# A change to a kernel

A Trainium2 kernel in raw Bass. Each change is traced through the code before it is run; then its result is given, and at the end why.

## The inputs

From the reference program:

~~~python
D_MODEL = 1024
BATCH = 1
SEQ = 512
DEPTH = 1
MLSTM_HEADS = 4
MLSTM_HEAD_DIM = D_MODEL // 8
MLSTM_WIDTH = MLSTM_HEADS * MLSTM_HEAD_DIM
HGRN_HEADS = 4
HGRN_HEAD_DIM = D_MODEL // 8
HGRN_WIDTH = HGRN_HEADS * HGRN_HEAD_DIM
MIX_WIDTH = MLSTM_WIDTH + HGRN_WIDTH
CONV_WIDTH = 4
MLSTM_CHUNK = 64
HGRN_CHUNK = 16
D_FF = ((8 * D_MODEL // 3 + 255) // 256) * 256
FFN_RESIDUAL_WEIGHT = 0.5
EPS = 1e-6
N_MOD = 9
M_NEG = -1e30
PROJ_SPLITS = [MLSTM_WIDTH, MLSTM_WIDTH, MLSTM_WIDTH, MLSTM_WIDTH, 2 * MLSTM_HEADS,
               HGRN_WIDTH, HGRN_WIDTH, HGRN_WIDTH, HGRN_WIDTH]
PROJ_WIDTH = sum(PROJ_SPLITS)
PROJ_IDX = list(np.cumsum(PROJ_SPLITS)[:-1])
DEPTH_2 = 2
N_MIXERS = 2
D_FF_2 = 4 * D_MODEL
NORM_EPS = 1e-6
GLA_HEADS = 4
GLA_DK = D_MODEL // 2 // GLA_HEADS
GLA_DV = D_MODEL // GLA_HEADS
GLA_GATE_RANK = 16
GLA_TAU = 16.0
GLA_CHUNK = 64
GLA_IN = 2 * GLA_HEADS * GLA_DK + 2 * D_MODEL + GLA_GATE_RANK
DIFF_HEADS = 8
DIFF_DV = 2 * DIFF_DH
Q_BLOCK = 128
def setup_inputs(seed=0):
    out = dict(first_inputs(seed))
    for name, value in second_inputs(seed + 1).items():
        if name != "x":
            out[name + "_2"] = value
    return out
def setup_inputs(seed=0):
    import zlib
    import numpy as np
    out = dict(_drawn_inputs(seed))
    spreads = {}
    factors = {'ffn1_pre_g': 4.922,
     'ffn1_post_g': 6.568,
     'mix_pre_g': 2.886,
     'mix_post_g': 3.35,
     'mlstm_conv_b': 64.0,
     'mlstm_norm_g': 20.392,
     'hgrn_lb_logits': 2.69,
     'hgrn_norm_g': 4.793,
     'ffn2_pre_g': 5.425,
     'ffn2_post_g': 7.495,
     'gla_b_a_2': 4.99,
     'gla_b_r_2': 8.0,
     'gla_norm_g_2': 5.782,
     'diff_lambda_2': 2.817,
     'diff_subln_g_2': 6.263}
    for name, (base, spread) in spreads.items():
        noise = np.random.default_rng([zlib.crc32(name.encode()), seed]).standard_normal(out[name].shape)
        drawn = base * np.exp(spread * noise) if base else spread * noise
        out[name] = __import__('jax').numpy.asarray(drawn.astype(out[name].dtype))
    for name, factor in factors.items():
        out[name] = (out[name] * factor).astype(out[name].dtype)
    return out
~~~

## The kernel

This version passes the check below. Parts that the changes do not touch are left out, as marked.

~~~python
import math
from collections import deque
from contextlib import ExitStack
import numpy as np
import concourse.bass as bass
from concourse import mybir
S = 512
D = 1024
NT = D // 128
EPS = 1e-6
NRAW = 6
NW = 4
NTMP = 8
FFN_GROUPS = (8, 6, 8)
HALVED = {"gla": 3, "mlp0": 3, "diff": 3, "mlp1": 2}
# ... lines 16 to 49 left out
    at, out = 0, {}
# ... lines 51 to 82 left out
        self.make, self.sem, self.count, self.at, self.emptied = make, {}, {}, {}, {}
        self.rehearsal = True
    def begin(self):
        self.rehearsal, self.count = False, {}
    def up(self, kind, *key, bank=None):
        if kind not in self.sem:
            self.sem[kind] = self.make("s_" + kind)
        n = self.count[kind] = self.count.get(kind, 0) + 1
        if self.rehearsal:
            assert (kind, key) not in self.at, (kind, key)
            self.at[kind, key] = n
            if bank is not None:
                self.emptied[bank] = (kind, key)
        assert self.at[kind, key] == n, (kind, key)
        return self.sem[kind], 1
    def on(self, kind, *key):
        if self.rehearsal:
            return None, 1
        return self.sem[kind], self.at[kind, key]
class Banks:
# ... lines 103 to 106 left out
        self.turn, self.before = deque(range(len(self.tiles))), {}
# ... lines 108 to 111 left out
        before, self.before[b], self.of[key] = self.before.get(b), key, b
        return self.tiles[b], before
    def let_go(self, key):
        self.turn.append(self.of[key])
    def at(self, *key):
        return self.tiles[self.of.get(key, 0)]
# ... lines 118 to 122 left out
        self.engine, self.seen = engine, {}
    def wait_ge(self, sem, value):
        if sem is None:
            return
        if self.seen.get(sem.name, 0) < value:
            self.seen[sem.name] = value
            self.engine.wait_ge(sem, value)
class Rehearsal:
    def matmul(self, *operands, **settings):
        return self
# ... lines 133 to 147 left out
    lin, ada, marks = [], {}, {}
# ... lines 149 to 152 left out
    def add(name, tag, width=1024):
# ... lines 154 to 188 left out
    k.lin, k.stream = lin, stream
    k.home, k.before, at = [], [], 0
# ... lines 191 to 206 left out
class Engine:
    def __init__(self, k, e):
        self.k, self.e, self.w, self.sig, self.u, self.ahead = k, e, Once(e), k.sig, 0, deque()
    def count(self, tag):
        assert self.k.lin[self.u][2] == tag, (self.k.lin[self.u], tag)
        self.u += 1
        return self.u - 1
class Pe(Engine):
    def bank(self, *key, hold=False):
        tile, before = self.k.banks.take(key, hold)
# ... lines 217 to 223 stand in the diff
        out = self.bank("u", u, hold=hold)
        w.wait_ge(*sig.on("wlo", u))
# ... lines 226 to 233 stand in the diff
        c = slice(at + 128 * kt, at + 128 * kt + 128)
        wh, wl = k.whi[:, slot, c], k.wlo[:, slot, c]
        e.matmul(out, wh, xh, start=first, stop=False)
        e.matmul(out, wh, xl, start=False, stop=False)
        mm = e.matmul(out, wl, xh, start=False, stop=last)
        if last:
            mm.then_inc(*self.sig.up(kind, u))
    def quadrants(self, tag, st):
# ... lines 242 to 244 left out
        slot, times = k.slot("lin", u)
        w.wait_ge(k.s_raw[slot], 16 * times)
        for kt in range(NT):
# ... lines 248 to 252 left out
    def last_units(self, st, tag, x, ready, many):
        w, sig = self.w, self.sig
        us = [self.count(tag) for _ in range(many)]
        for t in range(2):
            for i, u in enumerate(us):
                out = half_of(self.bank("u" if t else "half", u), t)
                w.wait_ge(*sig.on("wlo", u))
                for kt in range(NT):
# ... lines 261 to 264 left out
                    xh, xl = x(kt)
                    w.wait_ge(*sig.on(*ready, kt))
                    self.three(out, u, kt, half_of(xh, t), half_of(xl, t), kt == 0, kt == 7, "lin" if t else "half")
    def first_units(self, tags, x, hi, before):
        w, sig, e, k = self.w, self.sig, self.e, self.k
        xh, xl, lo, st = x
        us = [self.count(tag) for tag in tags]
        outs = {u: self.bank("u", u) for u in us[0:2]}
        def high(kt, u, t):
            c, key = slice(128 * kt, 128 * kt + 128), (*st, kt) if t else (*st, kt, 0)
            w.wait_ge(*sig.on(hi, *key))
            w.wait_ge(*sig.on("wlo", u))
# ... lines 277 to 303 left out
        k, w, sig = self.k, self.w, self.sig
# ... lines 305 to 318 left out
    def pair(self, tags, x, hi, order=range(8), hook=None):
        w, sig, e, k = self.w, self.sig, self.e, self.k
        xh, xl, lo, st = x
        us = [self.count(tag) for tag in tags]
        outs = [self.bank("u", u) for u in us]
        order = list(order)
# ... lines 325 to 346 left out
    def tokens(self, tag, x):
        w, sig, e, k = self.w, self.sig, self.e, self.k
        xh, xl, lo, st = x
        outs = [self.bank("t", self.u, j) for j in range(4)]
        for kp in range(4):
            u = self.count(tag)
            w.wait_ge(*sig.on("wlo", u))
            for j in range(4):
                for k2 in range(2):
# ... lines 356 to 358 left out
                    wh, wl = k.whi[:, k.home[u][0], c], k.wlo[:, k.home[u][0], c]
# ... lines 360 to 365 left out
    def four(self, tags, x, hi, early, lag):
        w, sig, e, k = self.w, self.sig, self.e, self.k
        xh, xl, lo, st = x
# ... lines 369 to 403 left out
        w, sig, k = self.w, self.sig, self.k
# ... lines 405 to 408 left out
        for kt in range(NT):
# ... lines 410 to 422 left out
        out, before = self.k.banks.next()
        if before is not None and not self.sig.rehearsal:
            self.w.wait_ge(*self.sig.on(self.sig.emptied[before][0], *self.sig.emptied[before][1]))
        for _ in range(n):
            self.e.matmul(out[:, 0:256], self.k.ones, self.k.cst[:, 0:256], start=True, stop=True)
    def warm_cold(self, n):
        out, _ = self.k.banks.next()
        self.w.wait_ge(*self.sig.on("bias1", "ones"))
        for _ in range(n):
            self.e.matmul(out[:, 0:256], self.k.tm(7)[:, 0:128], self.k.tm(7)[:, 0:256], start=True, stop=True)
    def warm(self, n, wide=S):
        out, before = self.k.banks.next()
        self.w.wait_ge(self.k.s_cst, 16)
        if before is not None and not self.sig.rehearsal:
            self.w.wait_ge(*self.sig.on(self.sig.emptied[before][0], *self.sig.emptied[before][1]))
        for _ in range(n):
            self.e.matmul(out[:, 0:wide], self.k.ones, self.k.cst[:, 0:wide], start=True, stop=True)
    def column(self, out, col, sq, first, last, js=range(4)):
        for j in js:
            for p in (0, 32, 64, 96):
# ... lines 443 to 453 stand in the diff
        out = self.bank("rows", *key)
        for q, t in enumerate(tiles):
            mm = self.e.matmul(out[32 * q:32 * q + 32, :], k.ones[:, 0:32], k.tm(t)[:, 0:S], start=True, stop=True)
        mm.then_inc(*self.sig.up("rows", *key))
    def turned_rows(self, key, tile, sel, bank, hold=False):
# ... lines 459 to 466 left out
    def first_totals(self):
        k, w, sig = self.k, self.w, self.sig
        out = self.bank("S", "start")
        for n in range(4):
            w.wait_ge(*sig.on("sq", "start", n))
            self.wide_column(out, k.tm(n), n == 0, False)
        w.wait_ge(*sig.on("dsum", "start", 4))
# ... lines 474 to 495 stand in the diff
        self.spread(("R", st + "h"), k.rs, 4)
        self.warm(2)
    def spread(self, key, cols, col, step=1):
# ... lines 499 to 504 left out
    def root(self, st, warm=2):
# ... lines 506 to 511 left out
    def ffn(self, st, counts, gated):
        k = self.k
        y = (k.yhi, k.ylo, "ylo", (st,))
        def up(g):
            tag, n = f"{st}_up{g}", counts[g] * (2 if gated else 1)
            done = 0
            if g == 0:
                done = 4 if gated else 3
                if not gated:
                    self.first_units([tag] * 3, y, "yhi", {"mlp0": "gla", "mlp1": "diff"}[st])
                elif st == "ffn1":
                    self.first_four(tag, y, "yhi")
                    for i in range(2):
                        k.banks.let_go(("shift", i))
                else:
                    self.four([tag] * 4, y, "yhi", 3, 2)
            for _ in range(done, n):
                self.linear(tag, y)
# ... lines 530 to 537 stand in the diff
        for g in range(1, len(counts)):
            up(g)
            down(g - 1)
        down(len(counts) - 1)
        if gated:
            self.bridge(st)
    def first_four(self, tag, x, hi):
        w, sig, e, k = self.w, self.sig, self.e, self.k
        xh, xl, lo, st = x
        us = [self.count(tag) for _ in range(4)]
        outs = [self.bank("u", u) for u in us]
        def high(kt, i):
            w.wait_ge(*sig.on(hi, *st, kt))
            w.wait_ge(*sig.on("whi", us[i]))
            c = slice(128 * kt, 128 * kt + 128)
            e.matmul(outs[i], k.whi[:, k.home[us[i]][0], c], xh[:, kt, :], start=kt == 0, stop=False)
            w.wait_ge(*sig.on("wlo", us[i]))
            e.matmul(outs[i], k.wlo[:, k.home[us[i]][0], c], xh[:, kt, :], start=False, stop=False)
        def low(kt, i):
            w.wait_ge(*sig.on(lo, *st, kt))
# ... lines 558 to 561 left out
        for n, step in enumerate(FIRST_STEPS):
# ... lines 563 to 581 left out
        w, sig, e, k = self.w, self.sig, self.e, self.k
# ... lines 583 to 630 left out
        w, sig, e, k = self.w, self.sig, self.e, self.k
# ... lines 632 to 634 left out
        at = 0
# ... lines 636 to 643 left out
    def mix(self):
        w, sig, e, k = self.w, self.sig, self.e, self.k
# ... lines 646 to 653 left out
        for _ in range(3):
            self.linear("hf", y)
        for _ in range(4):
# ... lines 657 to 685 left out
        def weights(h):
# ... lines 687 to 742 left out
        self.linear("mo", y)
        self.turned_rows(("m",), k.tm(1)[:, 0:S], heads, ("mrow",))
        def mlstm_spreads():
            w.wait_ge(*sig.on("hroot", "m"))
            for h in range(4):
                self.spread(("mR", h), k.hs[1], h, 4)
# ... lines 749 to 756 stand in the diff
        y = (k.yhi, k.ylo, "ylo", ("gla",))
        self.four(["gq"] * 4, y, "yhi", 3, 2)
        self.quadrants("ga", "gla")
        first_key = self.linear("gk", y, hold=True)
# ... lines 761 to 766 left out
        for _ in range(3):
# ... lines 768 to 806 left out
        for _ in range(6 - HALVED["gla"]):
            self.linear("go", x)
        self.last_units("gla", "go", lambda kt: (k.yhi[:, kt, :], k.ylo[:, kt, :]), ("ylo", "glax"), HALVED["gla"])
    def diff(self):
        w, sig, e, k = self.w, self.sig, self.e, self.k
# ... lines 812 to 814 left out
        first = self.u - 4
        outs = {}
        def part(n, kt):
            u, last = first + n, 7 if n < 24 else 3
            st, at = ("diff", kt) if n < 24 else ("diffx", kt if n < 29 else kt + 4)
            xh, xl = k.x_in(st, at)
# ... lines 821 to 837 left out
        for n, kt in k.d_before[0:4]:
            part(n, kt)
        turn(2)
        for n, kt in k.d_before[4:]:
# ... lines 842 to 876 left out
        def spread(h):
            g, n, _ = k.dgroups[h]
# ... lines 879 to 903 left out
        for n, kt in k.d_parts[34]:
            part(n, kt)
        norm_columns(7)
        for n, kt in k.d_parts[35]:
            part(n, kt)
        spread(7)
        for n, kt in k.d_parts[36]:
# ... lines 911 to 934 left out
class Act(Engine):
# ... lines 936 to 938 left out
    def prep_to(self, u):
        k, w = self.k, self.w
        while self.ready <= min(u, len(k.lin) - 1):
            n = self.ready
            if k.lin[n][2] in QUADRANTS:
                self.ready += 1
                continue
            width = k.lin[n][3]
            slot, times = k.slot("lin", n)
            w.wait_ge(k.s_raw[slot], 16 * times)
            for old in k.before[n]:
                w.wait_ge(*self.sig.on("lin", old))
            home, at = k.home[n]
            self.e.activation(k.whi[:, home, at:at + width], k.raw[:, slot, 0:width],
                              k.ACT.Copy).then_inc(*self.sig.up("whi", n))
            self.ready += 1
# ... lines 955 to 975 left out
    def ready_root(self):
        self.w.wait_ge(self.k.s_near, 16)
        self.e.activation(self.k.stat[:, 16:17], self.k.eps, self.k.ACT.Sqrt)
# ... lines 979 to 984 left out
    def last_units(self, st, g, tag, nx=None, v_shift=None):
        k, w, sig, e = self.k, self.w, self.sig, self.e
        first = NT - HALVED[st]
        us = [self.count(tag) for _ in range(first, NT)]
        self.prep_to(us[-1])
        def squared(n, t):
            w.wait_ge(*sig.on("acc", st, g, n, t))
            w.wait_ge(*sig.on("sqadd", st, n - 3, *((t,) if n - 3 >= first else ())))
            self.square("sq", (st, n, t), half_of(k.tm(5 + (n - 1) % 3)[:, 0:S], t), half_of(k.h[:, n, :], t))
        def root(t):
            c = slice(2 * t, 2 * t + 2)
            w.wait_ge(*sig.on("tot", st, t))
            e.activation(k.rs[:, c], k.banks.at("S", st)[:, c], k.ACT.Sqrt, bias=k.eps, scale=1.0 / D).then_inc(
# ... lines 998 to 1027 left out
        high(7, 0)
        self.prep_to(us[-1] + 4)
        for n in range(NT):
# ... lines 1031 to 1042 stand in the diff
    def root(self, st):
        k = self.k
        self.w.wait_ge(*self.sig.on("tot", st))
        self.w.wait_ge(k.s_near, 16)
        self.e.activation(k.rs[:, 0:4], k.banks.at("S", st)[:, 0:S:128], k.ACT.Sqrt, bias=k.eps,
                          scale=1.0 / D).then_inc(*self.sig.up("rsq", st, bank=("S", st) if st != "start" else None))
    def rows_out(self, key, t):
        self.w.wait_ge(*self.sig.on("rows", *key))
        self.e.activation(self.k.tm(t)[:, 0:S], self.k.banks.at("rows", *key), self.k.ACT.Copy).then_inc(
# ... lines 1052 to 1056 left out
    def prenorm(self, st, sums, v_shift):
        k, w, sig = self.k, self.w, self.sig
# ... lines 1059 to 1061 left out
                              bias=k.mod[:, 8 * v_shift + n:8 * v_shift + n + 1]).then_inc(*sig.up("yfull", st, n))
        self.root(sums[:-1])
        self.prep_to(self.u + NW - 1)
# ... lines 1065 to 1070 stand in the diff
            self.e.activation(k.yhi[:, n, :], k.tm(n)[:, 0:S], k.ACT.Identity,
                              bias=k.mod[:, 8 * v_shift + n:8 * v_shift + n + 1]).then_inc(*sig.up("yhi", st, n))
            if st != "ffn2" and n > 1:
                whole(n - 2)
        if st != "ffn2":
            whole(6)
            whole(7)
    def first_norm(self):
        k, w, sig = self.k, self.w, self.sig
        def rows_out(p):
            w.wait_ge(*sig.on("rows", "shift", p))
            self.e.activation(k.first_shift[p][:, 0:256], k.banks.at("shift", p % 2)[:, 0:256], k.ACT.Copy).then_inc(
# ... lines 1083 to 1085 left out
        for n in range(NT):
# ... lines 1087 to 1095 left out
            w.wait_ge(*sig.on("scaled", "ffn1", n))
            w.wait_ge(*sig.on("mod0", n // 2))
            self.e.activation(k.yhi[:, n, :], k.tm(n)[:, 0:S], k.ACT.Identity,
                              bias=k.mod[:, n:n + 1]).then_inc(*sig.up("yhi", "ffn1", n))
            if n == 2:
                self.prep_to(2)
    def ffn(self, st, counts, gated):
        k, w, sig, e = self.k, self.w, self.sig, self.e
        fn = k.ACT.Silu if gated else k.ACT.Relu
        before = []
        def up(g):
            for i in range(counts[g]):
                tag, first = f"{st}_up{g}", (g, i) == (0, 0)
                if first:
                    self.four([tag] * 4)
                u = self.unit(tag)
                buf = k.tm(len(before) % 4)[:, 0:S]
                w.wait_ge(*sig.on("lin", u))
                if len(before) >= 4:
                    w.wait_ge(*sig.on("alo", *before[-4]))
                before.append((st, g, i))
                e.activation(buf, k.banks.at("u", u), fn).then_inc(*sig.up("hid", st, g, i, bank=("u", u)))
                if gated:
                    self.unit(tag)
                w.wait_ge(*sig.on("hid2", st, g, i))
                if g >= 2 and i == 0:
                    w.wait_ge(*sig.on("lin", k.last[f"{st}_dn{g - 2}"]))
                e.activation(k.ahi[st][g % 2][:, i, :], buf, k.ACT.Copy).then_inc(*sig.up("ahi", st, g, i))
# ... lines 1124 to 1136 stand in the diff
                    else:
                        self.square_end(st, n)
        up(0)
        for g in range(1, len(counts)):
            up(g)
            down(g - 1)
        down(len(counts) - 1)
    def to_y(self, st, n, src, *ready):
        self.w.wait_ge(*self.sig.on(*ready))
        hi, _ = self.k.x_in(st, n)
        self.e.activation(hi, d4(src) if len(hi.shape) == 3 else src, self.k.ACT.Copy).then_inc(
            *self.sig.up("yhi", st, n))
    def decay(self, st, bg):
        k, w, sig, e = self.k, self.w, self.sig, self.e
        bg()
        for n, hh in enumerate(k.levels[st]):
            for h in range(4):
# ... lines 1154 to 1167 left out
                elif hh == 64:
                    if st == "gla":
                        w.wait_ge(*sig.on("attd", st, h, -1))
                    e.activation(k.attd[st][0:64, h, :, 64:128], bank[0:64, 0:256].rearrange("p (j t) -> p j t", j=4),
                                 k.ACT.Copy).then_inc(*sig.up("atto", st, h, n, bank=("sc", st, h, n)))
                elif hh == 128:
                    e.activation(atto[:, h, 0:128], bank[:, 0:128], k.ACT.Copy)
                    e.activation(atto[:, h, 640:768], bank[:, 128:256], k.ACT.Copy).then_inc(
                        *sig.up("atto", st, h, n, bank=("sc", st, h, n)))
                else:
                    e.activation(atto[:, h, 128:640], bank, k.ACT.Copy).then_inc(
                        *sig.up("atto", st, h, n, bank=("sc", st, h, n)))
            bg()
    def mix(self):
        k, w, sig, e, F = self.k, self.w, self.sig, self.e, self.k.ACT
# ... lines 1183 to 1222 left out
        bank = k.banks.at("gsel")
# ... lines 1224 to 1259 left out
        def weights(h):
# ... lines 1261 to 1278 left out
        def outputs(h):
            w.wait_ge(*sig.on("mout", h))
            e.activation(k.mqk[:, h, :], k.banks.at("mo", h), F.Copy).then_inc(*sig.up("ho", "m", h, bank=("mo", h)))
# ... lines 1282 to 1303 left out
        w.wait_ge(*sig.on("lin", k.last["mo"]))
        for h in range(4):
            if h == 2:
                gate(self.count)
# ... lines 1308 to 1310 left out
        def mlstm_normed():
            for h in range(4):
                self.to_y("mixx", h, k.mo[:, h, :], "hn", "m", h)
# ... lines 1314 to 1322 stand in the diff
    def gla(self):
        k, w, sig, e, F = self.k, self.w, self.sig, self.e, self.k.ACT
        self.four(["gq"] * 4)
        for i in range(4):
            u = self.unit("gq")
            w.wait_ge(*sig.on("lin", u))
            e.activation(k.gq[:, i, :], k.banks.at("u", u), F.Copy, scale=128.0 ** -0.5).then_inc(
# ... lines 1330 to 1333 left out
        e.activation(k.tm(1)[:, 0:S], k.banks.at("u", u), F.Copy).then_inc(*sig.up("galr", bank=("u", u)))
# ... lines 1335 to 1397 left out
        k, w, sig, e, F = self.k, self.w, self.sig, self.e, self.k.ACT
# ... lines 1399 to 1431 left out
        for n, kt in k.d_before:
# ... lines 1433 to 1493 left out
        k, w, sig, e = self.k, self.w, self.sig, self.e
# ... lines 1495 to 1517 left out
class Dve(Engine):
# ... lines 1519 to 1521 left out
    def prep_to(self, u):
        k, w, sig, e, ALU = self.k, self.w, self.sig, self.e, self.k.ALU
        place = k.place["lin", min(u, len(k.lin) - 1)]
        while self.pos <= place:
            n = self.pos
            self.pos += 1
            kind, what = k.stream[n]
            raw = k.raw[:, n % NRAW, :]
            if kind == "lin":
                for v in k.complete.get(what - 4, []):
                    self.need(v)
                if k.lin[what][2] in QUADRANTS:
                    continue
                width = k.lin[what][3]
                w.wait_ge(*sig.on("whi", what))
                home, at = k.home[what]
                e.tensor_tensor(k.wlo[:, home, at:at + width], raw[:, 0:width], k.f(k.whi[:, home, at:at + width]),
                                ALU.subtract).then_inc(*sig.up("wlo", what))
            else:
                self.ada(*what)
    def ada(self, v, n):
        k, w, sig = self.k, self.w, self.sig
        at = 8 * v + n
# ... lines 1545 to 1547 left out
        else:
            slot, times = k.slot("ada", (v, n))
# ... lines 1550 to 1588 left out
    def last_units(self, st, g, tag, v_gate, nx=None, pre=None, v_shift=None, v_scale=None):
        k, w, sig, e, ALU = self.k, self.w, self.sig, self.e, self.k.ALU
        A = k.coef[:, 0:8]
        first = NT - HALVED[st]
# ... lines 1593 to 1664 left out
    def first_norm(self, g):
        k, w, sig, e, ALU = self.k, self.w, self.sig, self.e, self.k.ALU
# ... lines 1667 to 1674 left out
        for n in (4, 6):
            w.wait_ge(k.s_tile[n + 1], 16)
            e.tensor_tensor(k.tm(n + 1)[:, 0:S], k.h[:, n + 1, :], k.h[:, n + 1, :], ALU.mult).then_inc(*sig.up("dsum", "square", n + 1))
            w.wait_ge(*sig.on("dsum", "square", n + 1))
            w.wait_ge(*sig.on("sq", "start", n))
            e.tensor_tensor(k.tm(n)[:, 0:S], k.tm(n)[:, 0:S], k.tm(n + 1)[:, 0:S], ALU.add).then_inc(*sig.up("dsum", "start", n))
        self.ada(1, 0)
        self.root("start")
        e.tensor_copy(k.rs[:, 8:12], k.banks.at("S", "start")[:, 0:S:128]).then_inc(
            *sig.up("ssum", "start", bank=("S", "start")))
        R = k.banks.at("R", "start")
        def low(n):
            w.wait_ge(*sig.on("yhi", "ffn1", n))
            e.scalar_tensor_tensor(k.ylo[:, n, :], k.tm(n)[:, 0:S], k.mod[:, n:n + 1], k.f(k.yhi[:, n, :]), ALU.add,
                                   ALU.subtract).then_inc(*sig.up("ylo", "ffn1", n))
# ... lines 1690 to 1693 left out
        for n in range(NT):
            w.wait_ge(*sig.on("bias1"))
            w.wait_ge(*sig.on("ada", 1, n))
            e.scalar_tensor_tensor(A[:, n:n + 1], k.mod[:, 8 + n:9 + n], one[:, n:n + 1], g[:, n:n + 1], ALU.add,
                                   ALU.mult).then_inc(*sig.up("coef", "ffn1", n))
            w.wait_ge(*sig.on("spread", "R", "start"))
            w.wait_ge(*sig.on("coef", "ffn1", n))
# ... lines 1701 to 1712 left out
            else:
# ... lines 1714 to 1718 left out
                if n in (2, 4):
                    self.prep_to(2 if n == 2 else 3)
    def coefficients(self, st, g, v_gate, half):
        k = self.k
        self.need(v_gate)
# ... lines 1724 to 1729 stand in the diff
            w.wait_ge(*sig.on("dsum", st, n - 1))
        self.e.tensor_tensor(k.tm(0)[:, 0:S], k.tm(0)[:, 0:S], buf, k.ALU.add).then_inc(*sig.up("dsum", st, n))
    def bridge_product(self, st, n, z):
        k, w, sig, e = self.k, self.w, self.sig, self.e
        if n >= 2:
            w.wait_ge(*sig.on("dsum", st, n - 1))
        w.wait_ge(*sig.on("coef", st + "z"))
        self.e.scalar_tensor_tensor(k.tm(0 if n == 0 else 1)[:, 0:S], z, k.coef[:, 8 + n:9 + n], k.h[:, n, :],
                                    k.ALU.mult, k.ALU.mult).then_inc(*sig.up("hz", st, n))
        if 0 < n < NT - 1:
            w.wait_ge(*sig.on("hz", st, n))
            self.add(st, n, k.tm(1)[:, 0:S])
# ... lines 1742 to 1748 stand in the diff
        e.scalar_tensor_tensor(A, k.mod[:, 8 * v_scale:8 * v_scale + 8], 1.0, g, ALU.add,
                               ALU.mult).then_inc(*sig.up("coef", nx))
# ... lines 1751 to 1770 stand in the diff
            w.wait_ge(*sig.on("hp" if n else "hv", st, n))
            w.wait_ge(*sig.on("coef", nx))
            w.wait_ge(*sig.on("spread", "R", st + "h"))
# ... lines 1774 to 1799 left out
    def gated(self, st, g, n, u, v_gate, t=None):
# ... lines 1801 to 1809 left out
    def ffn(self, st, counts, gated, v_gate, post_g=None):
        k, w, sig, e, ALU = self.k, self.w, self.sig, self.e, self.k.ALU
        at = 0
        def up(g):
            nonlocal at
            for i in range(counts[g]):
                tag, first = f"{st}_up{g}", (g, i) == (0, 0)
                if first:
                    self.four([tag] * 4)
                buf = k.tm(at % 4)[:, 0:S]
                at += 1
                u = self.unit(tag)
                if gated:
                    u = self.unit(tag)
                    w.wait_ge(*sig.on("lin", u))
                w.wait_ge(*sig.on("hid", st, g, i))
                e.tensor_tensor(buf, buf, k.banks.at("u", u) if gated else buf, ALU.mult).then_inc(
                    *sig.up("hid2", st, g, i, bank=("u", u) if gated else None))
                w.wait_ge(*sig.on("ahi", st, g, i))
                e.tensor_tensor(k.alo[st][g % 2][:, i, :], buf, k.f(k.ahi[st][g % 2][:, i, :]),
                                ALU.subtract).then_inc(*sig.up("alo", st, g, i))
        def down(g):
            for n in range(NT - HALVED[st] if not gated and g == 3 else NT):
                u = self.unit(f"{st}_dn{g}")
                if not gated:
# ... lines 1835 to 1849 stand in the diff
                        w.wait_ge(*sig.on("acc", st, g, n))
                        self.bridge_product(st, n, yac)
        up(0)
        for g in range(1, len(counts)):
            up(g)
            down(g - 1)
        if gated:
            self.coefficients(st, post_g, v_gate, 0.5)
        down(len(counts) - 1)
    def to_y(self, st, n, src):
        self.w.wait_ge(*self.sig.on("yhi", st, n))
        hi, lo = self.k.x_in(st, n)
        self.e.tensor_tensor(lo, d4(src) if len(hi.shape) == 3 else src, self.k.f(hi),
                             self.k.ALU.subtract).then_inc(*self.sig.up("ylo", st, n))
    def decay(self, st, q, kk, fd, forget, bg):
        k, w, sig, e, ALU = self.k, self.w, self.sig, self.e, self.k.ALU
        attd, end = k.attd[st], 63 if st == "gla" else 0
        for h in range(4):
# ... lines 1868 to 1874 left out
            w.wait_ge(*sig.on("attz", "mix"))
# ... lines 1876 to 1902 left out
    def mix(self):
        k, w, sig, e, ALU = self.k, self.w, self.sig, self.e, self.k.ALU
# ... lines 1905 to 1984 left out
        def weights(h):
# ... lines 1986 to 2053 left out
        us = self.pair(["wout", "wout"], mlstm_normed)
        self.coefficients("mix", k.pc("mix_post_g", 0, 8), 5, 1.0)
        for n in range(NT):
            if n >= 2:
# ... lines 2058 to 2065 stand in the diff
        chunks = k.tm(6)[:, 0:S]
        for tag in ("gq", "gq", "gq", "gq"):
            self.unit(tag)
# ... lines 2069 to 2093 left out
        for _ in range(2):
# ... lines 2095 to 2133 left out
    def diff(self):
        k, w, sig, e, ALU = self.k, self.w, self.sig, self.e, self.k.ALU
# ... lines 2136 to 2171 left out
        for _ in range(4):
# ... lines 2173 to 2182 left out
        def variance(g):
            first = sum(k.dsizes[:g])
            last, n = first + k.dsizes[g] - 1, 4 * k.dsizes[g]
            sums = k.dsum[:, 4 * first:4 * first + n]
# ... lines 2187 to 2251 left out
        k, w, sig, e, pc = self.k, self.w, self.sig, self.e, self.k.pc
# ... lines 2253 to 2267 left out
class Pool(Engine):
    def squares(self, st):
        k, w, sig, ALU = self.k, self.w, self.sig, self.k.ALU
        total = k.tm(4)[:, 0:S]
        first = NT - HALVED[st]
# ... lines 2273 to 2286 left out
        k, w, sig, ALU = self.k, self.w, self.sig, self.k.ALU
# ... lines 2288 to 2292 left out
                self.e.tensor_tensor(acc, acc, k.tm(total + 1)[:, 0:S], ALU.add).then_inc(*sig.up(kind + "add", st, n))
# ... lines 2294 to 2296 left out
    def decay(self, st, kk, fd, forget, kin):
        k, w, sig = self.k, self.w, self.sig
        end = 63 if st == "gla" else 0
        for h in range(4 if st == "gla" else 0):
            kv = kk[:, h, :].rearrange("p (b i) -> p b i", i=64)
            last = fd[:, h, :].rearrange("p (b i) -> p b i", i=64)[:, :, 63]
# ... lines 2303 to 2319 left out
        k, w, sig, e, ALU = self.k, self.w, self.sig, self.e, self.k.ALU
# ... lines 2321 to 2356 left out
class Sp(Engine):
    def program(self):
        k, w, sig, e = self.k, self.w, self.sig, self.e
# ... lines 2360 to 2373 left out
        for n, (kind, what) in enumerate(k.stream):
            slot = n % NRAW
            if n < 4:
                continue
            if n >= NRAW:
                kind0, what0 = k.stream[n - NRAW]
                if kind0 == "lin":
                    w.wait_ge(*sig.on("lin" if k.lin[what0][2] in QUADRANTS else "wlo", what0))
                else:
                    w.wait_ge(*sig.on("ada", *what0))
            if kind == "ada":
                v, i = what
                src = k.dram["ada"][v, i] if v < 9 else k.dram["ada_2"][v - 9, i]
                e.dma_start(k.raw[:, slot, :], src).then_inc(k.s_raw[slot], 16)
                continue
            name, i, tag, width = k.lin[what]
            e.dma_start(k.raw[:, slot, 0:width], k.dram[name][i]).then_inc(k.s_raw[slot], 16)
# ... lines 2391 to 2401 left out
def build_program(nc, dram, out):
# ... lines 2403 to 2408 left out
    with ExitStack() as ctx:
        def sb(name, shape, dt=fp32, stack=ctx):
            return stack.enter_context(nc.sbuf_tensor(name, shape, dt))
# ... lines 2412 to 2417 left out
        k.whi = sb("whi", [128, NW, 1024], f32r)
        k.wlo = sb("wlo", [128, NW, 1024], f32r)
        k.cst = sb("cst", [128, NCONST])
        k.msk = sb("msk", [128, 8, 128], u8)
        k.par = sb("par", [128, NP])
# ... lines 2423 to 2429 stand in the diff
        tmps = sb("tmps", [128, NTMP, 516])
        k.tm = lambda i: tmps[:, i, :]
        k.rs = sb("rs", [128, 16])
        hs = sb("hs", [128, 52])
        k.hs = [hs[:, 16 * i:16 * i + 16] for i in range(3)] + [hs[:, 48:52]]
        k.banks = Banks([ctx.enter_context(nc.psum_tensor(f"bank{i}", [128, S], fp32))[:, :] for i in range(8)])
        k.ahi, k.alo, k.yac, k.attd, k.atto = {}, {}, {}, {}, {}
# ... lines 2437 to 2442 left out
        with ExitStack() as s:
            first = sb("first", [128, 2, NT, 1024], fp32, s)
# ... lines 2445 to 2454 left out
            attd = k.attd["mix"] = sb("attd", [128, 4, 4, 128], fp32, s)
            atto = k.atto["mix"] = sb("atto", [128, 4, 768], fp32, s)
# ... lines 2457 to 2462 left out
        k.mix_out = lambda n: attd[:, n, :, :].rearrange("p j t -> p (j t)") if n < 4 else k.hk[:, n - 4, :]
# ... lines 2464 to 2483 left out
            k.dsum = sb("dsum", [128, 32], fp32, s)
# ... lines 2485 to 2496 left out
        k.sig = Signals(sem)
        k.ident = k.cst[:, IDENT:IDENT + 128]
        k.ones = k.cst[:, ONES:ONES + 128]
# ... lines 2500 to 2522 left out
        k.slot = lambda kind, what: (k.place[kind, what] % NRAW, k.place[kind, what] // NRAW + 1)
        tags = [x[2] for x in k.lin]
        k.first = {t: tags.index(t) for t in tags}
        k.last = {t: len(tags) - 1 - tags[::-1].index(t) for t in tags}
# ... lines 2527 to 2530 left out
        with nc.Block() as block:
            @block.tensor
            def _(e):
                Pe(k, e).program()
            @block.scalar
            def _(e):
                Act(k, e).program()
            @block.vector
            def _(e):
                Dve(k, e).program()
            @block.gpsimd
            def _(e):
                Pool(k, e).program()
            @block.sync
            def _(e):
# ... lines 2546 to 2579 left out
        gate, up, down = (x[f"{b}_w_{p}"][0] for p in ("gate", "up", "down"))
# ... lines 2581 to 2626 left out
~~~

## The check

Each version is built for the chip and then run in the instruction-level simulator with its race detector on. The run must end, and the outputs must be finite and agree with the reference within bounds. A version can fail by a data race, a semaphore race, a deadlock, NaN or inf, wrong values, a read of memory that it has not written, or a refusal by the build. The simulator fills memory that was never written with NaN and refuses most reads of bytes that still belong to an earlier tile. The race detector takes semaphore waits and drains, with what follows from them, as order. Queue order serves between TensorE's matmuls and transposes, except in the row-tile case below; on another engine it does not order a compute instruction's write after an earlier compute instruction's read, whatever the distance. It also counts as data races, when nothing orders them, two engines on one PSUM bank and 32-partition quadrant, reads included; two matmuls from different row tiles of one tiling mode into one bank and quadrant; and two Pool instructions in which different Q7 cores both read or both write the same 16 partitions, the cores being counted from each operand's start partition. A wait on an engine's compute instruction covers its earlier compute instructions. Most reads of SBUF or PSUM bytes last written under another tensor's name are refused, padding included.

## Change 1, to the kernel above

~~~diff
--- before.py
+++ after.py
@@ -217,7 +217,7 @@
         if before is not None and not self.sig.rehearsal:
             self.w.wait_ge(*self.sig.on(self.sig.emptied[before][0], *self.sig.emptied[before][1]))
         return tile
-    def linear(self, tag, x, order=range(8), kts=None, hold=False):
+    def linear(self, tag, x, order=range(8), kts=None, hold=False, late=None):
         w, sig, e, k = self.w, self.sig, self.e, self.k
         xh, xl, lo, st = x
         u = self.count(tag)
@@ -226,8 +226,29 @@
         order = list(order if kts is None else range(kts))
         for kt in order:
             w.wait_ge(*sig.on(lo, *st, kt))
+            if late and kt == order[-1]:
+                late()
             self.three(out, u, kt, xh[:, kt, :], xl[:, kt, :], kt == order[0], kt == order[-1])
         return u
+    def held(self, st, g, x, kts, late):
+        w, sig, e, k = self.w, self.sig, self.e, self.k
+        xh, xl, lo, key = x
+        u = self.count(f"{st}_dn{g}")
+        out = k.banks.at("y7", st) if g else self.bank("y7", st, hold=True)
+        w.wait_ge(*sig.on("wlo", u))
+        for kt in range(kts):
+            w.wait_ge(*sig.on(lo, *key, kt))
+            if late and kt == kts - 1:
+                late()
+            slot, at = k.home[u]
+            c = slice(at + 128 * kt, at + 128 * kt + 128)
+            wh, wl = k.whi[:, slot, c], k.wlo[:, slot, c]
+            e.matmul(out, wh, xh[:, kt, :], start=g == 0 and kt == 0, stop=False)
+            e.matmul(out, wh, xl[:, kt, :], start=False, stop=False)
+            mm = e.matmul(out, wl, xh[:, kt, :], start=False, stop=g == 2 and kt == kts - 1)
+        mm.then_inc(*sig.up("lin", u))
+        if g == 2:
+            k.banks.let_go(("y7", st))
     def three(self, out, u, kt, xh, xl, first, last, kind="lin"):
         e, k = self.e, self.k
         slot, at = k.home[u]
@@ -443,11 +464,12 @@
                 mm = self.e.matmul(out[p:p + 32, col + j:col + j + 1], sq[:, 128 * j + p:128 * j + p + 32], self.k.one,
                                    start=first and j == js[0], stop=last and j == js[-1])
         return mm
-    def wide_column(self, out, sq, first, last):
+    def wide_column(self, out, sq, first, last, weights=None):
+        weights = self.k.ones[:, 0:32] if weights is None else weights
         for j in range(4):
             for p in (0, 32, 64, 96):
                 mm = self.e.matmul(out[p:p + 32, 128 * j:128 * j + 32], sq[:, 128 * j + p:128 * j + p + 32],
-                                   self.k.ones[:, 0:32], start=first and j == 0, stop=last and j == 3)
+                                   weights, start=first and j == 0, stop=last and j == 3)
         return mm
     def rows(self, key, tiles):
         k = self.k
@@ -474,22 +496,25 @@
         self.wide_column(out, k.tm(4), False, False)
         w.wait_ge(*sig.on("dsum", "start", 6))
         self.wide_column(out, k.tm(6), False, True).then_inc(*sig.up("tot", "start"))
+    def bridge_early(self, st):
+        w, sig, k = self.w, self.sig, self.k
+        out, hz = self.bank("S", st), self.bank("hz", st)
+        w.wait_ge(*sig.on("dsum", st, 6))
+        self.wide_column(hz, k.tm(0), True, False)
+        w.wait_ge(*sig.on("sqadd", st, 6))
+        self.wide_column(out, k.tm(4), True, False)
     def bridge(self, st):
         w, sig, k = self.w, self.sig, self.k
-        out, hz, cz = self.bank("S", st), self.bank("hz", st), self.bank("cz", st)
-        w.wait_ge(*sig.on("sqadd", st, 6))
-        self.wide_column(out, k.tm(4), True, False)
-        w.wait_ge(*sig.on("dsum", st, 6))
-        self.wide_column(hz, k.tm(0), True, False)
+        out, hz, cz = k.banks.at("S", st), k.banks.at("hz", st), self.bank("cz", st)
         w.wait_ge(*sig.on("czadd", st, 6))
         self.wide_column(cz, k.tm(6), True, False)
         w.wait_ge(*sig.on("sq", st, 7))
         self.wide_column(out, k.tm(5), False, True).then_inc(*sig.up("tot", st))
+        w.wait_ge(*sig.on("coef", st + "zz"))
+        self.wide_column(cz, k.tm(5), False, True, k.coef[:, 16:17].to_broadcast([128, 32])).then_inc(
+            *sig.up("tot", "cz", st))
         w.wait_ge(*sig.on("hz", st, 7))
         self.wide_column(hz, k.tm(1), False, True).then_inc(*sig.up("tot", "hz", st))
-        w.wait_ge(*sig.on("cz", st, 7))
-        self.wide_column(cz, k.tm(7), False, True).then_inc(*sig.up("tot", "cz", st))
-        self.warm(1, 256)
         self.root(st, 0)
         self.warm(1, 256)
         self.w.wait_ge(*sig.on("rrow", st + "h"))
@@ -530,8 +555,10 @@
         def down(g):
             a = (k.ahi[st][g % 2], k.alo[st][g % 2], "alo", (st, g))
             last = not gated and g == len(counts) - 1
-            for n in range(NT - HALVED[st] if last else NT):
+            for n in range(NT - HALVED[st] if last else NT - 1 if gated else NT):
                 self.linear(f"{st}_dn{g}", a, kts=counts[g])
+            if gated:
+                self.held(st, g, a, counts[g], (lambda: self.bridge_early(st)) if g == 2 else None)
             if last:
                 self.last_units(st, f"{st}_dn{g}", lambda kt: (a[0][:, kt, :], a[1][:, kt, :]), ("alo", st, g), HALVED[st])
         up(0)
@@ -749,8 +776,9 @@
         x = (k.yhi, k.ylo, "ylo", ("mixx",))
         order = [4, 5, 6, 7, 0, 1, 2, 3]
         self.pair(["wout", "wout"], x, "yhi", order, lambda kt: mlstm_spreads() if kt == 0 else None)
-        for _ in range(6):
+        for _ in range(5):
             self.linear("wout", x, order)
+        self.linear("wout", x, order, late=lambda: self.bridge_early("mix"))
         self.bridge("mix")
     def gla(self):
         w, sig, e, k = self.w, self.sig, self.e, self.k
@@ -1031,12 +1059,13 @@
             high(n, 1)
     def bridge_square(self, st, n, z):
         k, w, sig = self.k, self.w, self.sig
-        if n == 7:
-            self.ready_root()
         if n >= 2:
             w.wait_ge(*sig.on("sqadd", st, n - 1))
+        if n >= 2 and n < 7:
             w.wait_ge(*sig.on("czadd", st, n - 1))
         self.square("sq", (st, n), k.tm(4 if n == 0 else 5)[:, 0:S], z)
+        if n == 7:
+            return
         w.wait_ge(*sig.on("coef", st + "z"))
         self.e.activation(k.tm(6 if n == 0 else 7)[:, 0:S], z, k.ACT.Square, scale=k.coef[:, 8 + n:9 + n]).then_inc(
             *sig.up("cz", st, n))
@@ -1065,6 +1094,11 @@
         w.wait_ge(*sig.on("ssum", sums[:-1]))
         self.e.activation(k.rs[:, 4:8], k.rs[:, 8:12], k.ACT.Sqrt, bias=k.eps,
                           scale=1.0 / D).then_inc(*sig.up("rsq", sums))
+        old, bank, out = {"ffn1h": ("ffn1", ("y7", "ffn1"), k.yac["ffn1"][:, 7, :]),
+                          "mixh": ("mix", ("u", k.last["wout"]), k.mix_out(7)),
+                          "ffn2h": ("ffn2", ("y7", "ffn2"), k.yac["ffn2"][:, 7, :])}[sums]
+        w.wait_ge(*sig.on("hz", old, 7))
+        self.e.activation(out, k.banks.at(*bank), k.ACT.Copy).then_inc(*sig.up("yac", old, 7, bank=bank))
         for n in range(NT):
             w.wait_ge(*sig.on("scaled", st, n))
             w.wait_ge(*sig.on("mod", v_shift))
@@ -1124,13 +1158,18 @@
         def down(g):
             for n in range(NT - HALVED[st] if not gated and g == 3 else NT):
                 u = self.unit(f"{st}_dn{g}")
-                if gated and g == 0:
+                if gated and g == 0 and n < 7:
                     w.wait_ge(*sig.on("lin", u))
                     e.activation(k.yac[st][:, n, :], k.banks.at("u", u), k.ACT.Copy).then_inc(
                         *sig.up("yac", st, n, bank=("u", u)))
                 if g == len(counts) - 1:
                     if n == NT - 1:
                         self.prep_to(self.u + NW - 2)
+                    if gated and n == 7:
+                        self.ready_root()
+                        w.wait_ge(*sig.on("lin", u))
+                        self.bridge_square(st, n, k.banks.at("y7", st))
+                        continue
                     w.wait_ge(*sig.on("acc", st, g, n))
                     if gated:
                         self.bridge_square(st, n, k.yac[st][:, n, :])
@@ -1314,9 +1353,13 @@
         us = self.pair(["wout", "wout"], mlstm_normed)
         for n in range(NT):
             u = us[n] if n < 2 else self.unit("wout")
-            w.wait_ge(*sig.on("lin", u))
             if n == NT - 1:
                 self.prep_to(self.u + NW - 2)
+                self.ready_root()
+                w.wait_ge(*sig.on("lin", u))
+                self.bridge_square("mix", n, k.banks.at("u", u))
+                continue
+            w.wait_ge(*sig.on("lin", u))
             e.activation(k.mix_out(n), k.banks.at("u", u), F.Copy).then_inc(*sig.up("yac", "mix", n, bank=("u", u)))
             w.wait_ge(*sig.on("yac", "mix", n))
             self.bridge_square("mix", n, k.mix_out(n))
@@ -1724,6 +1767,9 @@
         self.w.wait_ge(*self.sig.on("mod", v_gate))
         self.e.scalar_tensor_tensor(k.coef[:, 8:16], k.mod[:, 8 * v_gate:8 * v_gate + 8], half, g, k.ALU.mult,
                                     k.ALU.mult).then_inc(*self.sig.up("coef", st + "z"))
+        self.w.wait_ge(*self.sig.on("coef", st + "z"))
+        self.e.tensor_tensor(k.coef[:, 16:17], k.coef[:, 15:16], k.coef[:, 15:16], k.ALU.mult).then_inc(
+            *self.sig.up("coef", st + "zz"))
     def add(self, st, n, buf):
         k, w, sig = self.k, self.w, self.sig
         if n > 1:
@@ -1742,7 +1788,7 @@
     def bridge(self, st, nx, z, g, v_shift, v_scale):
         k, w, sig, e, ALU = self.k, self.w, self.sig, self.e, self.k.ALU
         A, C = k.coef[:, 0:8], k.coef[:, 8:16]
-        r, r2, total, t = k.rs[:, 0:4], k.rs[:, 4:8], k.rs[:, 8:12], k.rs[:, 12:16]
+        r, total, t = k.rs[:, 0:4], k.rs[:, 8:12], k.rs[:, 12:16]
         hz, cz = k.banks.at("hz", st)[:, 0:S:128], k.banks.at("cz", st)[:, 0:S:128]
         self.need(v_scale)
         w.wait_ge(*sig.on("mod", v_scale))
@@ -1751,20 +1797,21 @@
         self.need(v_shift)
         self.root(st)
         w.wait_ge(*sig.on("rrow", st))
-        e.tensor_tensor(r2, r, r, ALU.mult).then_inc(*sig.up("ssum", "step", st, 0))
+        w.wait_ge(*sig.on("tot", "cz", st))
+        e.tensor_tensor(t, cz, r, ALU.mult).then_inc(*sig.up("ssum", "step", st, 0, bank=("cz", st)))
         w.wait_ge(*sig.on("tot", "hz", st))
-        e.tensor_tensor(t, hz, r, ALU.mult).then_inc(*sig.up("ssum", "step", st, 1, bank=("hz", st)))
+        w.wait_ge(*sig.on("ssum", "step", st, 0))
+        e.scalar_tensor_tensor(t, hz, 2.0, t, ALU.mult, ALU.add).then_inc(*sig.up("ssum", "step", st, 1, bank=("hz", st)))
         w.wait_ge(*sig.on("ssum", "step", st, 1))
-        e.scalar_tensor_tensor(total, t, 2.0, total, ALU.mult, ALU.add).then_inc(*sig.up("ssum", "step", st, 2))
-        w.wait_ge(*sig.on("tot", "cz", st))
+        e.tensor_tensor(t, t, r, ALU.mult).then_inc(*sig.up("ssum", "step", st, 2))
         w.wait_ge(*sig.on("ssum", "step", st, 2))
-        e.tensor_tensor(t, cz, r2, ALU.mult).then_inc(*sig.up("ssum", "step", st, 3, bank=("cz", st)))
+        e.tensor_tensor(total, total, t, ALU.add).then_inc(*sig.up("ssum", "step", st, 3))
         w.wait_ge(*sig.on("ssum", "step", st, 3))
-        e.tensor_tensor(total, total, t, ALU.add).then_inc(*sig.up("ssum", "step", st, 4))
-        w.wait_ge(*sig.on("ssum", "step", st, 4))
         e.tensor_scalar(total, total, 0.0, None, ALU.max).then_inc(*sig.up("ssum", st))
         R, R2 = k.banks.at("R", st), k.banks.at("R", st + "h")
         def post(n):
+            if n == 7:
+                w.wait_ge(*sig.on("yac", st, 7))
             e.scalar_tensor_tensor(k.tm(n)[:, 0:S], z(n), C[:, n:n + 1], R, ALU.mult, ALU.mult).then_inc(
                 *sig.up("post", st, n, bank=("R", st) if n == 7 else None))
         def scaled(n):
@@ -1835,15 +1882,17 @@
                     if g:
                         w.wait_ge(*sig.on("acc", st, g - 1, n))
                     self.gated(st, g, n, u, v_gate)
-                elif g:
+                elif g == 2 and n == 7:
+                    self.prep_to(self.u + NW - 2)
+                    w.wait_ge(*sig.on("sq", st, 7))
+                    self.bridge_product(st, n, k.banks.at("y7", st))
+                elif g and n < 7:
                     if g == 1:
                         w.wait_ge(*sig.on("yac", st, n))
                     else:
                         w.wait_ge(*sig.on("acc", st, g - 1, n))
                     w.wait_ge(*sig.on("lin", u))
                     yac = k.yac[st][:, n, :]
-                    if g == 2 and n == NT - 1:
-                        self.prep_to(self.u + NW - 2)
                     e.tensor_tensor(yac, yac, k.banks.at("u", u), ALU.add).then_inc(
                         *sig.up("acc", st, g, n, bank=("u", u)))
                     if g == 2:
@@ -2058,8 +2107,12 @@
                 self.unit("wout")
             if n == NT - 1:
                 self.prep_to(self.u + NW - 2)
-            w.wait_ge(*sig.on("yac", "mix", n))
-            self.bridge_product("mix", n, k.mix_out(n))
+            if n < NT - 1:
+                w.wait_ge(*sig.on("yac", "mix", n))
+                self.bridge_product("mix", n, k.mix_out(n))
+            else:
+                w.wait_ge(*sig.on("sq", "mix", 7))
+                self.bridge_product("mix", n, k.banks.at("u", k.last["wout"]))
     def gla(self):
         k, w, sig, e, ALU = self.k, self.w, self.sig, self.e, self.k.ALU
         self.four(["gq"] * 4)
@@ -2423,7 +2476,7 @@
         k.mod = sb("mod", [128, 168])
         k.crow = sb("crow", [128, 1024])
         k.sil = sb("sil", [128, 8])
-        k.coef = sb("coef", [128, 16])
+        k.coef = sb("coef", [128, 17])
         k.stat = sb("stat", [128, 17])
         k.lbc = sb("lbc", [128, 8, 4])
         k.lamb = sb("lamb", [128, 8])
~~~

### Trace

1. Hunks in order.
   - Pe `linear`: gains a `late` hook before the last kt.
   - Pe `held`: accumulates unit n=7 of the down groups in one held bank `("y7", st)`.
   - `wide_column`: optional moving operand.
   - Pe `bridge_early` and `bridge`: S and hz banks are opened earlier; cz is finished from `tm(5)` with `coef[:,16:17]`; one `warm` goes.
   - Pe `ffn` and `mix`: use these.
   - Act `bridge_square`: no cz for n=7.
   - Act `prenorm`: copies n=7 out of PSUM.
   - Act `ffn` and `mix`: n=7 is squared straight from PSUM.
   - Dve `coefficients`: writes coef column 16.
   - Dve `bridge`: rs steps reordered, r2 gone, `post(7)` waits for yac.
   - Dve `ffn` and `mix`: the n=7 product reads PSUM.
   - `coef` grows from 16 to 17 columns.

2. Accumulation in y7. At g=0, kt=0 `start=g == 0 and kt == 0` is true. At g=1 and g=2 no start is given, and the last stop is at g=2, kt=7. Could another start clear its bits? The Trainium skill's PSUM page says a first matmul clears only its own 2 KiB bank. `hold=True` keeps this bank away from other users until `let_go(("y7", st))`, and no reader comes before `lin` of the g=2 unit. The sums equal the former yac adds.

3. Does the held bank starve the rotation? With y7 held, seven banks turn. `first_four` and `four` take their banks at up(0), before y7 is taken; afterwards, while y7 is held, only `linear` units and `bridge_early` take banks. In down(2), n=0..6 take seven banks, S takes n=0's, hz n=1's and cz n=2's; each is emptied by `acc`. After `let_go`, y7 is last in the queue, behind every other bank.

4. When does PE reuse y7? It then waits on the `emptied` entry, `("yac", st, 7)`, raised in `prenorm`. That copy needs `ssum`, `rsq` and `hz 7`. `ssum` needs `tot cz`, `tot hz` and `rrow st`, none of which lies behind a reuse of that bank. For mix, u(last) precedes S, hz, cz and the R and warm banks, so reuse comes about eight takes later. Even a `warm(2)` landing on it would wait only for ACT work that PE has already enabled. No cycle.

5. Does `bridge_early` inside the last kt block itself? It waits `dsum st 6` and `sqadd st 6`. dsum 6 comes from `bridge_product(6)`, fed by acc 6 (or yac mix 6), fed by `lin` of n=6, already issued. sqadd 6 needs ACT's square 6 and Pool. None needs `lin` of n=7. ACT's `prep_to(self.u + NW - 2)` at n=7 reaches unit u+3, which at full width takes u-1's home slot; it precedes ACT's wait on `lin u`. Dve's `prep_to` at n=7 follows the dsum 6 issue. Closed on the printed lines; the bodies of `unit` and `ada` are left out.

6. PSUM sharing on y7. PE writes, then `lin u`; ACT waits it and squares; Dve waits `sq st 7` and multiplies; ACT waits `hz old 7` and copies; PE reuses after yac. One engine at a time throughout. The mix bank `("u", k.last["wout"])` follows the same chain. Dve's product has one PSUM input and `k.h` in SBUF, so the rule of at most one PSUM tensor input holds.

7. cz for n=7. Formerly `tm(7) = (c7 z7)^2` times ones; now `tm(5) = z7^2` times c7 squared. `coef[:,16:17]` is `coef[:,15:16]` squared, and 15 is 8+7. The broadcast moving operand is 128 x 32 fp32, like the ones slice. Written before read? `coefficients` waits `coef st z`, writes, raises `zz`, and PE waits `zz`. It runs before `down(len(counts)-1)`, and in mix before the n loop, so PE cannot be stuck. Rewriting at the next stage comes after Dve waited `tot cz`, hence after PE's reads.

8. Scratch lifetimes.
   - tm(5) at n=7 is written after `sqadd 6`, so Pool has read square 6.
   - PE reads tm(5) twice, then `tot cz`, which Dve waits before any post write.
   - tm(7) is last read by Pool for czadd 6; PE waits that before `tot cz`.
   - tm(1) at hz 7 waits dsum 6, and PE's read ends at `tot hz`.
   - tm(0) and tm(4) are read early, with no later write until `post`.
   Does skipping the czadd wait at n=7 lose an order? That wait guarded the n=7 write of tm(7), which is gone.

9. Dve bridge arithmetic. t = cz·r; t = 2·hz + t; t = t·r; total += t. That equals total + 2·hz·r + cz·r². Each step waits the previous `ssum step` value before reading, and the final max waits step 3. Step 4 is gone with its only reader. rs[4:8] now has only ACT's Sqrt as first writer in the stage, after `ssum`. PE raises tot in the order st, cz, hz, and waits name each by key, so the counts follow.

10. `prenorm` copy. `yac st 7` is raised once: ffn skips n=7 at g=0, mix `continue`s. All yac increments come from ACT, in program order. Destinations are `k.yac[..][:,7,:]` and `k.mix_out(7)`, the tensors that `post` reads; `post(7)` waits the increment. Does ACT wait for anything behind `post(7)` before the copy? Only `ssum` and `hz`, both issued earlier on Dve. The dict evaluates `k.yac["ffn2"]` at every call; its assignment is in left-out lines, though `ffn` indexes the same entries.

11. Other users of n=7. Dve's g=0 and g=1 passes at n=7 now only count; g=2 takes the new branch, so `acc st g 7` is never raised for the gated ffn, and the printed gated waits on it went too (ACT `continue`s before it). `lin` is still raised by `held`, so the waits on `k.last[f"{st}_dn{g - 2}"]` and slot reuse stand. `coef` grows 4 bytes per partition.

12. Weighing. No fault was followed to a failure. The riskiest new access is the three-way use of the y7 bank by PE, ACT and Dve; it is closed by `w.wait_ge(*sig.on("hz", old, 7))` together with `up("yac", old, 7, bank=bank)`. The remaining doubt lies in left-out prep and bank-rotation lines. The forecast is a pass.

Verdict before the run: it passes the check (chance of passing: 85 in 100).

### Result

The version passed the check. It also gave the right result on a Trainium2 chip.

## Why change 1 passed

A near version failed with a data race:

~~~text
PsumBankConflict: PSUM bank conflict (core 0): DVE READ(bank1) and the earlier Activation READ(bank1) both use PSUM bank 1, partitions 0-31, and nothing orders them: the earlier instruction is Activation instruction #163 and engine DVE is only synchronized with Activation instructions through #161.
Prior Instruction I-13106 : ACT Activation wait:S[s_sqadd]>=6 out=[dt.float32@tmps_set+2580:[[4128, 128], [1, 512]]] in=[dt.float32@bank1_set:[[512, 128], [1, 512]], 0, 1, 0] func=ActivationFunctionType.Square  update:S[s_sq]++1
[cut]
~~~

From that version to this one:

~~~diff
--- before.py
+++ after.py
@@ -1885,5 +1885,5 @@
                 elif g == 2 and n == 7:
                     self.prep_to(self.u + NW - 2)
-                    w.wait_ge(*sig.on("lin", u))
+                    w.wait_ge(*sig.on("sq", st, 7))
                     self.bridge_product(st, n, k.banks.at("y7", st))
                 elif g and n < 7:
@@ -2112,5 +2112,5 @@
                 self.bridge_product("mix", n, k.mix_out(n))
             else:
-                w.wait_ge(*sig.on("lin", k.last["wout"]))
+                w.wait_ge(*sig.on("sq", "mix", 7))
                 self.bridge_product("mix", n, k.banks.at("u", k.last["wout"]))
     def gla(self):
~~~

The delicate place is unit n=7, which no longer passes through an SBUF copy first: ACT squares it straight from PSUM (`self.bridge_square(st, n, k.banks.at("y7", st))`) and DVE multiplies the same bank in `bridge_product`. Both need only that the matmuls have finished, so `lin` alone would let the two engines read one bank together.

`w.wait_ge(*sig.on("sq", st, 7))` in the Dve `ffn`, and its "mix" twin, put the DVE read after ACT's square, and hence after `lin`, which ACT waited for.

The near version waited for `lin` in those two lines. Its message names a DVE read and an ACT Square read of bank1, with DVE synchronised only through ACT instruction #161 while the Square is #163. The Square's output offset 2580 is 5 × 516, that is `k.tm(5)`, the n=7 destination. The stage is likely ffn1, which the message does not say.

The deciding rule, that reads of one bank and quadrant by two engines conflict, is the checker's. The Trainium skill's PSUM page agrees: ScalarE-read with VectorE-read raised the collision on every measured execute.

Later accesses are chained too: ACT's copy waits `hz` 7, and PE's reuse waits `yac` 7. The near version on a chip: not run.

The trace in hindsight. The forecast was right. Step 6 decided it: "Dve waits `sq st 7` and multiplies", the very wait that the near version lacks.

Step 10 is false in "Only `ssum` and `hz`": before the copy ACT also waits `tot` and `k.s_near` in `root`, and the waits inside `prep_to`. None lies behind `post(7)`. Step 12 is false in "it is closed by" `hz` and `yac`: those order DVE before ACT's copy and the copy before PE's reuse, while the ACT square before DVE's read is ordered by `sq`.

Steps 3 and 4 rest on the left-out bodies of `Banks`; step 5 on `unit` and `ada`; step 10 on the assignment of `k.yac["ffn2"]`. The pass settles these doubts for the simulated run.

To carry over. When a change lets two engines read a matmul result directly from its PSUM bank instead of from an SBUF copy, check that one reader waits for the other reader's increment, because a shared wait for the matmul leaves the two reads unordered.
